# A change to a kernel

A Trainium2 kernel in Tile for eight cores. Each change is traced through the code before it is run; then its result is given, and at the end why.

## The inputs

From the reference program:

~~~python
D_MODEL = 1024
BATCH = 1
SEQ = 2048
DEPTH = 1
HEAD_DIM = 64
N_Q_HEADS = 8
N_KV_HEADS = 2
GROUP = N_Q_HEADS // N_KV_HEADS
ATTN_WIDTH = N_Q_HEADS * HEAD_DIM
KV_WIDTH = N_KV_HEADS * HEAD_DIM
WINDOW = 128
BLOCK = 128
ROT_DIM = HEAD_DIM // 4
ROPE_THETA = 500000.0
CONV_WIDTH = D_MODEL - ATTN_WIDTH
CONV_K = 3
MIX_WIDTH = ATTN_WIDTH + CONV_WIDTH
IN_SPLITS = [ATTN_WIDTH, KV_WIDTH, KV_WIDTH, ATTN_WIDTH,
             CONV_WIDTH, CONV_WIDTH, CONV_WIDTH, CONV_WIDTH]
IN_WIDTH = sum(IN_SPLITS)
EPS = 1e-5
kernel_name = "hybrid_swa_sink_shortconv_block"
_drawn_inputs = setup_float32
def setup_float32(seed: int = 0) -> dict:
    key = jax.random.key(0)
    ks = jax.random.split(key, 8)
    f32 = jnp.float32
    x = jax.random.normal(ks[0], (BATCH, SEQ, D_MODEL), f32)
    norm_g = 1.0 + 0.02 * jax.random.normal(ks[1], (D_MODEL,), f32)
    w_in = jax.random.normal(ks[2], (D_MODEL, IN_WIDTH), f32) * D_MODEL ** -0.5
    sinks = 0.5 * jax.random.normal(ks[3], (N_Q_HEADS,), f32)
    conv_w = jax.random.normal(ks[4], (CONV_K, CONV_WIDTH), f32) * CONV_K ** -0.5
    w_out = jax.random.normal(ks[5], (MIX_WIDTH, D_MODEL), f32) * MIX_WIDTH ** -0.5
    final_g = 1.0 + 0.02 * jax.random.normal(ks[6], (D_MODEL,), f32)
    return {"x": x, "norm_g": norm_g, "w_in": w_in, "sinks": sinks,
            "conv_w": conv_w, "w_out": w_out, "final_g": final_g}
def setup_float32(seed=0):
    import zlib
    import numpy as np
    out = dict(_drawn_inputs(seed))
    spreads = {}
    factors = {'norm_g': 3.397, 'sinks': 64.0, 'final_g': 7.503}
    for name, (base, spread) in spreads.items():
        noise = np.random.default_rng([zlib.crc32(name.encode()), seed]).standard_normal(out[name].shape)
        drawn = base * np.exp(spread * noise) if base else spread * noise
        out[name] = __import__('jax').numpy.asarray(drawn.astype(out[name].dtype))
    for name, factor in factors.items():
        out[name] = (out[name] * factor).astype(out[name].dtype)
    return out
def setup_inputs():
    return {k: jnp.asarray(v).astype(jnp.bfloat16) for k, v in setup_float32(0).items()}
~~~

## The kernel

This version passes the check below.

~~~python
import numpy as np
import ml_dtypes
from contextlib import ExitStack
from concourse import bass, mybir
from concourse.libnrt import PhysicalAddress, logical_to_physical_core_id
from concourse.replica_groups import get_dma_mask_from_physical
BF = mybir.dt.bfloat16
F32 = mybir.dt.float32
ALU = mybir.AluOpType
ACT = mybir.ActivationFunctionType
ET = mybir.EngineType
SEQ, D, NCORE = 2048, 1024, 8
TOK = SEQ // NCORE
KC = D // 128
QC, KCOL, VC, GA, BG, CG, HI, GC = 0, 512, 640, 768, 1280, 1792, 2304, 2816
EPS = 1e-5
NEG = -1e30
def input_shard_spec():
    return {"x": (None, ("core_a", "core_b", "hbm"), None)}
def _tables():
    freq = 500000.0 ** (-np.arange(0, 16, 2, dtype=np.float32) / 16.0)
    rope = np.zeros((NCORE, 128, 2, TOK), np.float32)
    mask = np.zeros((NCORE, 128, 2, 256), np.float32)
    flag = np.ones((NCORE, 128, 1), np.float32)
    flag[0] = 0.0
    qi = np.arange(128)[:, None]
    kj = np.arange(256)[None, :]
    band = (kj > qi) & (kj <= qi + 128)
    for c in range(NCORE):
        pos = (c * TOK + np.arange(TOK)).astype(np.float32)
        ang = pos[None, :] * freq[:, None].astype(np.float32)
        rope[c, :, 0, :] = 1.0
        for h in range(2):
            rope[c, h * 64 : h * 64 + 8, 0] = np.cos(ang)
            rope[c, h * 64 + 8 : h * 64 + 16, 0] = np.cos(ang)
            rope[c, h * 64 : h * 64 + 8, 1] = -np.sin(ang)
            rope[c, h * 64 + 8 : h * 64 + 16, 1] = np.sin(ang)
        for t in range(2):
            ok = band & ((kj >= 128) if (c == 0 and t == 0) else True)
            mask[c, :, t, :] = np.where(ok, 0.0, NEG)
    pairs = np.zeros((128, 2, 128), np.float32)
    for i, n in enumerate((64, 32)):
        pairs[:, i, :] = np.arange(128)[:, None] % n == np.arange(128)[None, :] % n
    sel = np.zeros((16, 4, 128), np.float32)
    for j in range(4):
        for p in range(128):
            h = 2 * j + p // 64
            sel[h, j, p] = sel[8 + h, j, p] = 0.5
    return rope, mask, flag, pairs, sel
def _phys(rank_base, rank):
    return logical_to_physical_core_id(rank_base + rank)
def _route(arm, dst_rank, engines=16):
    base = arm.logical - arm.logical % 8
    dst = _phys(base, dst_rank)
    mask = get_dma_mask_from_physical(int(arm) % 128, dst)
    bits = [b for b in range(16) if mask >> b & 1][:engines]
    pa = PhysicalAddress.from_phys(dst, node_id=arm.node_id_4)
    return dict(pid=pa.pnc, routing_id=pa.rid, dma_engine_mask=sum(1 << b for b in bits))
def _sent_by(arm, src_rank):
    base = arm.logical - arm.logical % 8
    full = bin(get_dma_mask_from_physical(_phys(base, src_rank), int(arm) % 128)).count("1")
    return min(full, 8) if src_rank in FAR else full
NEAR, FAR = (0, 1, 2, 3), (4, 5, 6, 7)
def kernel(tc, ins, outs):
    nc = tc.nc
    x, w_in, w_out = ins["x"], ins["w_in"], ins["w_out"]
    norm_g, sinks, conv_w, final_g = ins["norm_g"], ins["sinks"], ins["conv_w"], ins["final_g"]
    xr = x.rearrange("o s d -> (o s) d")
    outr = outs[0].rearrange("o s d -> (o s) d")
    bf = ml_dtypes.bfloat16
    rope_np, mask_np, flag_np, pair_np, sel_np = _tables()
    rope_d = nc.inline_tensor(rope_np.astype(bf), name="ropetab")
    mask_d = nc.inline_tensor(mask_np.astype(bf), name="masktab")
    flag_d = nc.inline_tensor(flag_np, name="flagtab")
    pair_d = nc.inline_tensor(pair_np, name="pairtab")
    sel_d = nc.inline_tensor(sel_np.astype(bf), name="seltab")
    with ExitStack() as st:
        cst = st.enter_context(tc.tile_pool(name="cst", bufs=1))
        wk = st.enter_context(tc.tile_pool(name="wk", bufs=2))
        ps = st.enter_context(tc.tile_pool(name="ps", bufs=8, space=bass.MemoryType.PSUM))
        def bank(dt=F32):
            return ps.tile([128, 512 if dt == F32 else 1024], dt, name="bank", tag="bank")
        recv1 = cst.tile([128, NCORE, D], BF, name="recv1")
        recv0 = cst.tile([128, NCORE, D], BF, name="recv0")
        HB = cst.tile([128, 3, 128], BF, name="HB")
        UH = cst.tile([128, 4, 2], BF, name="UH")
        cc = st.enter_context(
            tc.collective(
                replica_groups=[list(range(8))],
                shared_outs=[recv1[:], recv0[:], HB[:], UH[:]],
                sems=10,
            )
        )
        S_KV, S_U = cc.sems[0], cc.sems[1]
        S_NEAR, S_FAR = cc.sems[2:6], cc.sems[6:10]
        ident = cst.tile([128, 128], BF, name="ident")
        nc.gpsimd.memset(ident[:], 1.0)
        nc.gpsimd.affine_select(
            out=ident[:], in_=ident[:], compare_op=ALU.is_equal, fill=0.0, base=0, pattern=[[-1, 128]],
            channel_multiplier=1,
        )
        pid = nc.gpsimd.partition_id()
        xs = [cst.tile([128, D], BF, name=f"x{t}") for t in range(2)]
        small = cst.tile([8, 128], BF, name="small")
        smallw = cst.tile([12, 128], BF, name="smallw")
        nc.scalar.dma_start(out=small[:], in_=norm_g.rearrange("(k p) -> k p", p=128))
        nc.sync.dma_start(out=xs[1][:], in_=xr[128:256, :])
        nc.sync.dma_start(out=xs[0][:], in_=xr[0:128, :])
        win = cst.tile([128, KC, 3328], BF, name="win")
        wv = w_in.rearrange("(k p) c -> p k c", p=128)
        flight = []
        def paced(i, depth):
            if len(flight) >= depth:
                tc.add_manual_dep(
                    i.ins, flight[-depth].ins.name,
                    mybir.DependencyInfo(mybir.DependencyClass.Sync, mybir.DependencyReason.DATA),
                    reason="pace",
                )
            flight.append(i)
        def load_w(c0, n, depth=3):
            paced(nc.sync.dma_start(out=win[:, :, c0 : c0 + n], in_=wv[:, :, c0 : c0 + n]), depth)
        load_w(KCOL, 256)
        rope = cst.tile([128, 2, TOK], BF, name="rope")
        nc.gpsimd.dma_start(out=rope[:], in_=rope_d[bass.ds(pid, 1)].rearrange("c p a f -> (c p) a f"))
        mask = cst.tile([128, 2, 256], BF, name="mask")
        nc.gpsimd.dma_start(out=mask[:], in_=mask_d[bass.ds(pid, 1)].rearrange("c p a f -> (c p) a f"))
        flag = cst.tile([128, 1], F32, name="flag")
        nc.gpsimd.dma_start(out=flag[:], in_=flag_d[bass.ds(pid, 1), :, :].rearrange("c p f -> (c p) f"))
        load_w(QC, 256)
        load_w(QC + 256, 256)
        load_w(GA, 256)
        snk = cst.tile([128, 8], BF, name="snk")
        nc.sync.dma_start(out=snk[:], in_=sinks.rearrange("(o h) -> o h", o=1).partition_broadcast(128))
        nc.sync.dma_start(out=smallw[:], in_=conv_w.rearrange("j (t p) -> (j t) p", p=128))
        load_w(GA + 256, 256)
        for half in range(2):
            for base in (CG, HI):
                load_w(base + 256 * half, 256)
        sel = cst.tile([16, 4, 128], BF, name="sel")
        nc.sync.dma_start(out=sel[:], in_=sel_d[:, :, :])
        for half in range(2):
            for base in (GC, BG):
                load_w(base + 256 * half, 256)
        gfin = cst.tile([128, D], BF, name="gfin")
        gfin2 = cst.tile([128, 512], BF, name="gfin2")
        gfin4 = cst.tile([128, 256], BF, name="gfin4")
        pairm = cst.tile([128, 2, 128], F32, name="pairm")
        wout = cst.tile([128, KC, D], BF, name="wout")
        for hf in range(4):
            paced(nc.sync.dma_start(
                out=wout[:, 2 * hf : 2 * hf + 2, :],
                in_=w_out[256 * hf : 256 * hf + 256, :].rearrange("(t p) c -> p t c", p=128),
            ), 4)
        gf = final_g.rearrange("(o h) -> o h", o=1)
        nc.sync.dma_start(out=gfin[:], in_=gf.partition_broadcast(128))
        for n, g in ((2, gfin2), (4, gfin4)):
            w, p = D // n, 128 // n
            for c in range(n):
                nc.sync.dma_start(out=g[c * p : c * p + p, :], in_=gf[:, c * w : c * w + w].partition_broadcast(p))
        nc.sync.dma_start(out=pairm[:], in_=pair_d[:, :, :])
        mhalf = cst.tile([128, 1], F32, name="mhalf")
        nc.gpsimd.memset(mhalf[:], -0.5)
        epsc = cst.tile([128, 1], F32, name="epsc")
        nc.gpsimd.memset(epsc[:], EPS)
        warm = cst.tile([128, 512], BF, name="warm")
        nc.vector.memset(warm[:], 0.0)
        ones = cst.tile([128, 128], F32, name="ones")
        nc.vector.memset(ones[:], 1.0)
        tiny = cst.tile([128, 1], F32, name="tiny")
        mixT = cst.tile([128, KC, TOK], BF, name="mixT")
        xgT = cst.tile([128, KC, TOK], BF, name="xgT")
        xnT = cst.tile([128, KC, TOK], BF, name="xnT")
        KV = cst.tile([128, 2, 3, 128], BF, name="KV")
        qT = cst.tile([128, 4, TOK], BF, name="qT")
        sg = cst.tile([128, 4, TOK], BF, name="sg")
        U = cst.tile([128, 4, 2 + TOK], BF, name="U")
        Y = cst.tile([128, 4, TOK], BF, name="Y")
        us = cst.tile([128, 4, 2], BF, name="us")
        pcol = cst.tile([128, 20], F32, name="pcol")
        nsnk = cst.tile([128, 8], F32, name="nsnk")
        psnk = cst.tile([128, 8], F32, name="psnk")
        msq = cst.tile([128, 2], F32, name="msq")
        rin = cst.tile([128, 2], F32, name="rin")
        nrin = cst.tile([128, 2], F32, name="nrin")
        rb = cst.tile([128, TOK], F32, name="rb")
        st.enter_context(tc.manual_schedule(engines={ET.PE, ET.DVE, ET.Activation}))
        def dummy(n):
            for _ in range(n):
                wb = bank()
                nc.tensor.matmul(wb[:], lhsT=warm[:, 0:128], rhs=warm[:], start=True, stop=True)
        nc.scalar.activation(tiny[:], ones[:, 0:1], ACT.Exp)
        dummy(5)
        tp0 = bank(BF)
        nc.tensor.transpose(tp0[:, 0:8], small[:], ident[0:8, 0:8])
        nc.vector.tensor_copy(pcol[:, 0:8], tp0[:, 0:8])
        tps = {}
        for t in (1, 0):
            tps[t] = bank(BF)
            for k in range(KC):
                nc.tensor.transpose(tps[t][:, k * 128 : (k + 1) * 128], xs[t][:, k * 128 : (k + 1) * 128], ident[:])
        dummy(2)
        for t in (1, 0):
            junk = wk.tile([128, D], BF, name="junk", tag="junk", bufs=2)
            nc.scalar.activation(junk[:], xs[t][:], ACT.Square, scale=1.0 / 32, accum_out=msq[:, t : t + 1])
            nc.gpsimd.tensor_tensor(msq[:, t : t + 1], msq[:, t : t + 1], epsc[:], ALU.add)
            nc.gpsimd.tensor_tensor(rin[:, t : t + 1], msq[:, t : t + 1], mhalf[:], ALU.pow)
        for t in (1, 0):
            nd = 8 if t == 1 else 5
            nc.vector.tensor_tensor(
                xgT[:, 0:nd, t * 128 : (t + 1) * 128],
                tps[t][:, 0 : nd * 128].rearrange("p (k c) -> p k c", k=nd),
                pcol[:, 0:nd].unsqueeze(2).to_broadcast([128, nd, 128]),
                ALU.mult,
            )
            for k in range(nd, 8):
                nc.scalar.activation(
                    xgT[:, k, t * 128 : (t + 1) * 128], tps[t][:, k * 128 : (k + 1) * 128], ACT.Copy,
                    scale=pcol[:, k : k + 1],
                )
        def proj(o, c0, t0=0, t1=TOK, src=xnT):
            for k in range(KC):
                nc.tensor.matmul(
                    o, lhsT=win[:, k, c0 : c0 + 128], rhs=src[:, k, t0:t1], start=(k == 0), stop=(k == KC - 1)
                )
        shuf = [(i ^ 8) if i < 16 else i for i in range(32)]
        def rotate(raw, nj):
            n = nj * TOK
            sh = wk.tile([128, 512], BF, name="sh", tag="sh", bufs=2)
            nc.vector.stream_shuffle(sh[:, 0:n], raw[:, 0:n], shuf)
            v = lambda a: a[:, 0:n].rearrange("p (j t) -> p j t", j=nj)
            tb = lambda i: rope[:, i : i + 1, :].to_broadcast([128, nj, TOK])
            nc.vector.tensor_tensor(v(sh), v(sh), tb(1), ALU.mult)
            nc.vector.tensor_tensor(v(raw), v(raw), tb(0), ALU.mult)
            return sh
        def raw_tile():
            return wk.tile([128, 512], BF, name="raw", tag="raw", bufs=2)
        kp, vp, rp = bank(), bank(), bank()
        proj(kp[:, 0:TOK], KCOL, src=xgT)
        for t in (1, 0):
            dg = wk.tile([128, 128], F32, name="dg")
            nc.scalar.activation(dg[:], ident[:], ACT.Copy, scale=rin[:, t : t + 1])
            nc.tensor.matmul(rp[:, t * 128 : (t + 1) * 128], lhsT=ones[:], rhs=dg[:], start=True, stop=True)
        nc.scalar.copy(rb[:], rp[:, 0:TOK])
        for t in (1, 0):
            for k in range(KC):
                nc.tensor.matmul(
                    vp[:, t * 128 : (t + 1) * 128],
                    lhsT=xgT[:, k, t * 128 : (t + 1) * 128],
                    rhs=win[:, k, VC : VC + 128],
                    start=(k == 0),
                    stop=(k == KC - 1),
                )
            nc.scalar.activation(
                KV[:, t, 2, :], vp[:, t * 128 : (t + 1) * 128], ACT.Copy, scale=rin[:, t : t + 1]
            )
        nc.gpsimd.tensor_tensor(
            xnT[:, 6:8, :], xgT[:, 6:8, :], rb[:].unsqueeze(1).to_broadcast([128, 2, TOK]), ALU.mult
        )
        raw = raw_tile()
        nc.vector.tensor_tensor(raw[:, 0:TOK], kp[:, 0:TOK], rb[:], ALU.mult)
        sh = rotate(raw, 1)
        for z in range(2):
            p = slice(z * 64, z * 64 + 64)
            nc.vector.tensor_tensor(
                KV[p, :, z, :],
                raw[p, 0:TOK].rearrange("p (t c) -> p t c", t=2),
                sh[p, 0:TOK].rearrange("p (t c) -> p t c", t=2),
                ALU.add,
            )
        for z in range(2):
            p, o = slice(z * 64, z * 64 + 64), slice(64 - z * 64, 128 - z * 64)
            nc.vector.tensor_copy(KV[o, :, z, :], KV[p, :, z, :])
        for arm in tc.SwitchCoreId([ET.Pool]):
            cc.remote_dma(HB[:], KV[:, 1], remote_sem=S_KV, **_route(arm, (arm.logical + 1) % 8, 8))
        cc.wait_inc(S_KV, 8, acquire=[HB[:]])
        nc.vector.tensor_scalar(nrin[:], rin[:], -1.0, None, ALU.mult)
        for h in range(2):
            ks = slice(3 * h, 3 * h + 3)
            nc.vector.tensor_tensor(
                xnT[:, ks, :], xgT[:, ks, :], rb[:].unsqueeze(1).to_broadcast([128, 3, TOK]), ALU.mult
            )
        qraw = []
        for g in range(2):
            qp = bank()
            for i in range(2):
                proj(qp[:, i * TOK : (i + 1) * TOK], QC + (2 * g + i) * 128, src=xgT)
            raw = raw_tile()
            nc.scalar.activation(raw[:], qp[:], ACT.Copy, scale=0.125)
            sh = rotate(raw, 2)
            nc.vector.tensor_tensor(
                qT[:, 2 * g : 2 * g + 2, :].rearrange("p j t -> p (j t)"), raw[:], sh[:], ALU.add
            )
        tpw = bank(BF)
        nc.tensor.transpose(tpw[:, 0:12], smallw[:], ident[0:12, 0:12])
        nc.vector.tensor_scalar(pcol[:, 8:20], tpw[:, 0:12], 0.5, None, ALU.mult)
        nc.vector.tensor_scalar(nsnk[:], snk[:], -1.0, None, ALU.mult)
        nc.vector.tensor_copy(psnk[:], snk[:])
        def gate_attn(g):
            gp = bank()
            for i in range(2):
                proj(gp[:, i * TOK : (i + 1) * TOK], GA + (2 * g + i) * 128)
            th = wk.tile([128, 512], BF, name="th", tag="th", bufs=2)
            nc.scalar.activation(th[:], gp[:], ACT.Tanh, scale=0.5)
            nc.vector.scalar_tensor_tensor(
                sg[:, 2 * g : 2 * g + 2, :].rearrange("p j t -> p (j t)"), th[:], 1.0, gp[:], ALU.add, ALU.mult
            )
        class Att:
            pass
        att = []
        for t in range(2):
            a = Att()
            a.sb = {}
            a.PT = {}
            a.rmax = cst.tile([128, 8], F32, name=f"rmax{t}")
            a.nm = cst.tile([128, 8], F32, name=f"nm{t}")
            a.es = cst.tile([128, 8], F32, name=f"es{t}")
            a.den = cst.tile([128, 8], F32, name=f"den{t}")
            a.rden = cst.tile([128, 8], F32, name=f"rden{t}")
            a.rr = cst.tile([128, 16], BF, name=f"rr{t}")
            a.rT = cst.tile([16, 128], BF, name=f"rT{t}")
            a.sm = cst.tile([128, 8, 256], F32, name=f"sm{t}")
            a.P = cst.tile([128, 8, 256], BF, name=f"P{t}")
            a.PT = cst.tile([128, 2, 2, 4, 128], BF, name=f"PT{t}")
            a.sgb = cst.tile([128, 4, 128], BF, name=f"sgb{t}")
            att.append(a)
        def scores_mm(t, g):
            sb = att[t].sb[g] = [bank() for z in range(2)]
            for i in range(2):
                for z in range(2):
                    p = slice(z * 64, z * 64 + 64)
                    q = qT[p, 2 * g + i, t * 128 : (t + 1) * 128]
                    o = sb[z][:, i * 256 : i * 256 + 256]
                    if t == 1:
                        nc.tensor.matmul(
                            o.rearrange("p (b s) -> p b s", b=2), lhsT=q, rhs=KV[p, :, g, :], start=True, stop=True
                        )
                    else:
                        nc.tensor.matmul(o[:, 0:128], lhsT=q, rhs=HB[p, g, :], start=True, stop=True)
                        nc.tensor.matmul(o[:, 128:256], lhsT=q, rhs=KV[p, 0, g, :], start=True, stop=True)
        def scores_max(t, g):
            a = att[t]
            for z in range(2):
                for i in range(2):
                    h = 4 * g + 2 * i + z
                    nc.vector.tensor_tensor_reduce(
                        out=a.sm[:, h, :],
                        in0=a.sb[g][z][:, i * 256 : i * 256 + 256],
                        in1=mask[:, t, :],
                        scale=1.0,
                        scalar=NEG,
                        op0=ALU.add,
                        op1=ALU.max,
                        accum_out=a.rmax[:, h : h + 1],
                    )
            hs = slice(4 * g, 4 * g + 4)
            nc.vector.scalar_tensor_tensor(
                a.nm[:, hs], a.rmax[:, hs], nrin[:, t : t + 1], nsnk[:, hs], ALU.mult, ALU.min
            )
            nc.vector.tensor_tensor(a.es[:, hs], a.nm[:, hs], psnk[:, hs], ALU.add)
        def scores_exp(t, g):
            a = att[t]
            for j in range(4):
                h = 4 * g + j
                nc.scalar.activation(
                    a.P[:, h, :], a.sm[:, h, :], ACT.Exp, bias=a.nm[:, h : h + 1], scale=rin[:, t : t + 1],
                    accum_out=a.den[:, h : h + 1],
                )
            if g == 1:
                nc.scalar.activation(a.es[:], a.es[:], ACT.Exp)
        def denom(t):
            a = att[t]
            nc.vector.tensor_tensor(a.den[:], a.den[:], a.es[:], ALU.add)
            nc.vector.reciprocal(a.rden[:], a.den[:])
            nc.vector.tensor_copy(a.rr[:, 0:8], a.rden[:])
            nc.vector.tensor_tensor(a.rr[:, 8:16], a.rden[:], a.rr[:, 0:8], ALU.subtract)
        def denom_T(t):
            a = att[t]
            tp = bank(BF)
            nc.tensor.transpose(tp[0:16, 0:128], a.rr[:], ident[:])
            nc.scalar.copy(a.rT[:], tp[0:16, 0:128])
        def denom_gate(t):
            a = att[t]
            bc = bank()
            for j in range(4):
                nc.tensor.matmul(
                    bc[:, j * 128 : (j + 1) * 128], lhsT=sel[:, j, :], rhs=a.rT[:], start=True, stop=True
                )
            nc.vector.tensor_tensor(
                a.sgb[:], sg[:, :, t * 128 : (t + 1) * 128], bc[:].rearrange("p (j q) -> p j q", j=4), ALU.mult
            )
        def probs_T(t, g):
            a = att[t]
            tp = bank(BF)
            for b in range(2):
                for j in range(4):
                    o = (b * 4 + j) * 128
                    nc.tensor.transpose(tp[:, o : o + 128], a.P[:, g * 4 + j, b * 128 : (b + 1) * 128], ident[:])
            nc.scalar.copy(a.PT[:, g], tp[:].rearrange("p (b j q) -> p b j q", b=2, j=4))
        def attend(t):
            a = att[t]
            op = bank()
            for g in range(2):
                for b in range(2):
                    for z in range(2):
                        v = HB[:, 2, g * 64 : g * 64 + 64] if t + b == 0 else KV[:, t + b - 1, 2, g * 64 : g * 64 + 64]
                        nc.tensor.matmul(
                            op[z * 64 : z * 64 + 64, g * 256 : g * 256 + 256],
                            lhsT=v,
                            rhs=a.PT[:, g, b].rearrange("p (i z) q -> p z i q", z=2)[:, z],
                            start=(b == 0),
                            stop=(b == 1),
                        )
            nc.vector.tensor_tensor(
                mixT[:, 0:4, t * 128 : (t + 1) * 128], op[:].rearrange("p (j q) -> p j q", j=4), a.sgb[:], ALU.mult
            )
        def conv_in(e):
            cp = bank()
            proj(cp[:, 0:TOK], CG + e * 128)
            proj(cp[:, TOK : 2 * TOK], HI + e * 128)
            return cp
        def conv_u(e, cp):
            cs = wk.tile([128, TOK], BF, name="cs")
            nc.scalar.copy(cs[:], cp[:, 0:TOK])
            nc.vector.tensor_tensor(U[:, e, 2:], cp[:, TOK : 2 * TOK], cs[:], ALU.mult)
        def conv_taps(e):
            n = TOK - 2
            c = 8 + e
            nc.gpsimd.tensor_scalar(Y[:, e, 2:], U[:, e, 2 : 2 + n], pcol[:, c : c + 1], None, ALU.mult)
        def conv_taps2(e):
            n = TOK - 2
            for tap in (1, 2):
                c = 8 + 4 * tap + e
                nc.vector.scalar_tensor_tensor(
                    Y[:, e, 2:], U[:, e, 2 + tap : 2 + tap + n], pcol[:, c : c + 1], Y[:, e, 2:], ALU.mult, ALU.add
                )
        def conv_edge():
            nc.vector.tensor_scalar(U[:, :, 0:2], UH[:], flag[:], None, ALU.mult)
            acc = wk.tile([128, 4, 2], F32, name="acc")
            tmp = wk.tile([128, 4, 2], F32, name="tmp")
            w = lambda j: pcol[:, 8 + 4 * j : 12 + 4 * j].unsqueeze(2).to_broadcast([128, 4, 2])
            nc.vector.tensor_tensor(acc[:], U[:, :, 0:2], w(0), ALU.mult)
            nc.vector.tensor_tensor(tmp[:], U[:, :, 1:3], w(1), ALU.mult)
            nc.vector.tensor_tensor(acc[:], acc[:], tmp[:], ALU.add)
            nc.vector.tensor_tensor(tmp[:], U[:, :, 2:4], w(2), ALU.mult)
            nc.vector.tensor_tensor(Y[:, :, 0:2], acc[:], tmp[:], ALU.add)
        def conv_gate(e, t0, t1):
            gb = bank()
            n = t1 - t0
            for i in range(2):
                proj(gb[:, 2 * i * n : (2 * i + 1) * n], GC + (e + i) * 128, t0, t1)
                proj(gb[:, (2 * i + 1) * n : (2 * i + 2) * n], BG + (e + i) * 128, t0, t1)
            v = gb[:, 0 : 4 * n].rearrange("p (i a c) -> p i a c", i=2, a=2)
            th = wk.tile([128, 2, 128], BF, name="thc")
            nc.scalar.activation(th[:, :, 0:n], v[:, :, 0, :], ACT.Tanh, scale=0.5)
            sc = wk.tile([128, 2, 128], BF, name="sc")
            nc.vector.scalar_tensor_tensor(sc[:, :, 0:n], th[:, :, 0:n], 1.0, v[:, :, 0, :], ALU.add, ALU.mult)
            nc.vector.tensor_tensor(sc[:, :, 0:n], sc[:, :, 0:n], Y[:, e : e + 2, t0:t1], ALU.mult)
            nc.vector.tensor_tensor(mixT[:, 4 + e : 6 + e, t0:t1], v[:, :, 1, :], sc[:, :, 0:n], ALU.mult)
        PIECES = [(128, 128, 1), (0, 64, 2), (64, 32, 4), (96, 32, 4)]
        def landing(i, ranks):
            t0, n, _ = PIECES[i]
            recv = recv1 if t0 >= 128 else recv0
            return recv[t0 % 128 : t0 % 128 + n, ranks, :]
        def rows(i):
            t0, n, _ = PIECES[i]
            return outr.rearrange("(r p) d -> p r d", p=TOK)[t0 : t0 + n]
        def exchange(i, y, stores):
            t0, n, w = PIECES[i]
            for arm in tc.SwitchCoreId([ET.Pool, ET.SP]):
                rank = arm.logical % 8
                if rank or w > 1:
                    sem = S_NEAR[i] if rank in NEAR else S_FAR[i]
                    r = _route(arm, 0, 16 if rank in NEAR else 8)
                    pieces = []
                    for c in range(w):
                        cols = slice(c * D // w, (c + 1) * D // w)
                        dst = bass.Dst(
                            landing(i, rank)[:, cols], rid=r["routing_id"], pnc=r["pid"], write_sem=sem.sem
                        )
                        pieces.append(([y[c * n : c * n + n, :]], [dst]))
                    cc.remote_dma_fused(
                        [bass.RemoteDMATransfer(dma_engine_mask=r["dma_engine_mask"], pieces=pieces)]
                    )
                if rank == 0:
                    for j, far in stores:
                        ranks, sem = (FAR, S_FAR[j]) if far else (NEAR, S_NEAR[j])
                        sl = slice(ranks[0], ranks[-1] + 1)
                        cc.wait_entry_barrier(synchronizes=[landing(j, sl)])
                        cc.wait_inc(
                            sem, sum(_sent_by(arm, r) for r in ranks if r or j), acquire=[landing(j, sl)]
                        )
                        nc.sync.dma_start(out=rows(j)[:, sl, :], in_=landing(j, sl))
        def out_early():
            t = 1
            s2 = wk.tile([128, 2], F32, name="s2")
            jk = wk.tile([128, D], BF, name="junk2", tag="junk", bufs=2)
            ob = [bank(), bank()]
            for n in range(2):
                sl = slice(n * 512, (n + 1) * 512)
                nc.tensor.matmul(ob[n][:], lhsT=ident[:], rhs=xs[t][:, sl], start=True, stop=False)
                for k in range(KC):
                    nc.tensor.matmul(
                        ob[n][:], lhsT=mixT[:, k, t * 128 : (t + 1) * 128], rhs=wout[:, k, sl],
                        start=False, stop=(k == KC - 1),
                    )
                nc.scalar.activation(jk[:, sl], ob[n][:], ACT.Square, scale=1.0 / 32, accum_out=s2[:, n : n + 1])
            return ob, s2
        def out_early2(ob, s2):
            ms = wk.tile([128, 1], F32, name="ms")
            nc.vector.tensor_scalar(ms[:], s2[:, 0:1], s2[:, 1:2], EPS, ALU.add, ALU.add)
            r = wk.tile([128, 1], F32, name="rout")
            nc.gpsimd.tensor_tensor(r[:], ms[:], mhalf[:], ALU.pow)
            y = recv1[:, 0, :]
            for n in range(2):
                sl = slice(n * 512, (n + 1) * 512)
                nc.vector.scalar_tensor_tensor(y[:, sl], ob[n][:], r[:], gfin[:, sl], ALU.mult, ALU.mult)
            return y
        def out_late(i):
            t0, n, w = PIECES[i]
            f = D // w
            ob = bank()
            for k in range(-1, KC):
                for c in range(w):
                    cols = slice(c * f, c * f + f)
                    if k < 0:
                        l, rh = ident[:, t0 : t0 + n], xs[0][:, cols]
                    else:
                        l, rh = mixT[:, k, t0 : t0 + n], wout[:, k, cols]
                    nc.tensor.matmul(ob[c * n : c * n + n, 0:f], lhsT=l, rhs=rh, start=(k < 0), stop=(k == KC - 1))
            jk = wk.tile([128, 512], BF, name="junk3", tag="junk", bufs=2)
            s = wk.tile([128, 1], F32, name="s")
            nc.scalar.activation(jk[:, 0:f], ob[:, 0:f], ACT.Square, scale=1.0 / 32, accum_out=s[:])
            return ob, s
        def out_late2(i, ob, s):
            t0, n, w = PIECES[i]
            f = D // w
            pb = bank()
            nc.tensor.matmul(pb[:, 0:1], lhsT=pairm[:, w // 4, :], rhs=s[:], start=True, stop=True)
            ms = wk.tile([128, 1], F32, name="ms")
            nc.vector.tensor_scalar(ms[:], pb[:, 0:1], EPS, None, ALU.add)
            r = wk.tile([128, 1], F32, name="rout")
            nc.gpsimd.tensor_tensor(r[:], ms[:], mhalf[:], ALU.pow)
            y = cst.tile([128, f], BF, name=f"y0{i}")
            nc.vector.scalar_tensor_tensor(
                y[:], ob[:, 0:f], r[:], (gfin2 if w == 2 else gfin4)[:], ALU.mult, ALU.mult
            )
            return y
        gate_attn(0)
        gate_attn(1)
        scores_mm(1, 0)
        scores_mm(1, 1)
        scores_max(1, 0)
        scores_max(1, 1)
        c0 = conv_in(0)
        scores_exp(1, 0)
        scores_mm(0, 0)
        conv_u(0, c0)
        scores_max(0, 0)
        scores_exp(1, 1)
        c1 = conv_in(1)
        scores_mm(0, 1)
        denom(1)
        scores_max(0, 1)
        conv_u(1, c1)
        c2 = conv_in(2)
        probs_T(1, 0)
        probs_T(1, 1)
        denom_T(1)
        scores_exp(0, 0)
        conv_u(2, c2)
        conv_taps(0)
        conv_taps(1)
        c3 = conv_in(3)
        denom_gate(1)
        attend(1)
        conv_taps2(0)
        conv_taps2(1)
        conv_u(3, c3)
        nc.vector.tensor_copy(us[:], U[:, :, TOK : TOK + 2])
        for arm in tc.SwitchCoreId([ET.Pool]):
            cc.remote_dma(UH[:], us[:], remote_sem=S_U, **_route(arm, (arm.logical + 1) % 8, 8))
        cc.wait_inc(S_U, 8, acquire=[UH[:]])
        conv_taps(2)
        conv_taps(3)
        scores_exp(0, 1)
        conv_gate(0, 128, 256)
        denom(0)
        conv_taps2(2)
        conv_taps2(3)
        probs_T(0, 0)
        conv_gate(2, 128, 256)
        probs_T(0, 1)
        denom_T(0)
        o1 = out_early()
        denom_gate(0)
        conv_edge()
        attend(0)
        y1 = out_early2(*o1)
        exchange(0, y1, [])
        conv_gate(0, 0, 64)
        conv_gate(2, 0, 64)
        o2 = out_late(1)
        conv_gate(0, 64, 128)
        y2 = out_late2(1, *o2)
        exchange(1, y2, [(0, 0)])
        conv_gate(2, 64, 128)
        o3 = out_late(2)
        o4 = out_late(3)
        y3 = out_late2(2, *o3)
        exchange(2, y3, [(0, 1), (1, 0)])
        y4 = out_late2(3, *o4)
        exchange(3, y4, [(2, 0), (1, 1), (3, 0), (2, 1), (3, 1)])
~~~

## The check

Each version is built for the chip and then run in the instruction-level simulator with its race detector on. The run must end, and the outputs must be finite and agree with the reference within bounds. A version can fail by a data race, a semaphore race, a deadlock, NaN or inf, wrong values, a read of memory that it has not written, or a refusal by the build. The simulator fills memory that was never written with NaN and refuses most reads of bytes that still belong to an earlier tile. Tile gives a tile its slot at its first write; tiles of one tag take their slots in the order in which the code first writes them, while other ready work may be reordered; a deadlock over slots is found when the kernel is built.

## Change 1, to the kernel above

~~~diff
--- before.py
+++ after.py
@@ -80,19 +80,18 @@
         ps = st.enter_context(tc.tile_pool(name="ps", bufs=8, space=bass.MemoryType.PSUM))
         def bank(dt=F32):
             return ps.tile([128, 512 if dt == F32 else 1024], dt, name="bank", tag="bank")
-        recv1 = cst.tile([128, NCORE, D], BF, name="recv1")
-        recv0 = cst.tile([128, NCORE, D], BF, name="recv0")
+        recv = [cst.tile([128, NCORE, D], BF, name=f"recv{t}") for t in range(2)]
         HB = cst.tile([128, 3, 128], BF, name="HB")
         UH = cst.tile([128, 4, 2], BF, name="UH")
         cc = st.enter_context(
             tc.collective(
                 replica_groups=[list(range(8))],
-                shared_outs=[recv1[:], recv0[:], HB[:], UH[:]],
-                sems=10,
+                shared_outs=[recv[1][:], recv[0][:], HB[:], UH[:]],
+                sems=12,
             )
         )
         S_KV, S_U = cc.sems[0], cc.sems[1]
-        S_NEAR, S_FAR = cc.sems[2:6], cc.sems[6:10]
+        S_NEAR, S_FAR = cc.sems[2:7], cc.sems[7:12]
         ident = cst.tile([128, 128], BF, name="ident")
         nc.gpsimd.memset(ident[:], 1.0)
         nc.gpsimd.affine_select(
@@ -141,7 +140,6 @@
         for half in range(2):
             for base in (GC, BG):
                 load_w(base + 256 * half, 256)
-        gfin = cst.tile([128, D], BF, name="gfin")
         gfin2 = cst.tile([128, 512], BF, name="gfin2")
         gfin4 = cst.tile([128, 256], BF, name="gfin4")
         pairm = cst.tile([128, 2, 128], F32, name="pairm")
@@ -152,7 +150,6 @@
                 in_=w_out[256 * hf : 256 * hf + 256, :].rearrange("(t p) c -> p t c", p=128),
             ), 4)
         gf = final_g.rearrange("(o h) -> o h", o=1)
-        nc.sync.dma_start(out=gfin[:], in_=gf.partition_broadcast(128))
         for n, g in ((2, gfin2), (4, gfin4)):
             w, p = D // n, 128 // n
             for c in range(n):
@@ -223,12 +220,12 @@
                     o, lhsT=win[:, k, c0 : c0 + 128], rhs=src[:, k, t0:t1], start=(k == 0), stop=(k == KC - 1)
                 )
         shuf = [(i ^ 8) if i < 16 else i for i in range(32)]
-        def rotate(raw, nj):
-            n = nj * TOK
+        def rotate(raw, nj, t0, t1):
+            n = nj * (t1 - t0)
             sh = wk.tile([128, 512], BF, name="sh", tag="sh", bufs=2)
             nc.vector.stream_shuffle(sh[:, 0:n], raw[:, 0:n], shuf)
             v = lambda a: a[:, 0:n].rearrange("p (j t) -> p j t", j=nj)
-            tb = lambda i: rope[:, i : i + 1, :].to_broadcast([128, nj, TOK])
+            tb = lambda i: rope[:, i : i + 1, t0:t1].to_broadcast([128, nj, t1 - t0])
             nc.vector.tensor_tensor(v(sh), v(sh), tb(1), ALU.mult)
             nc.vector.tensor_tensor(v(raw), v(raw), tb(0), ALU.mult)
             return sh
@@ -258,7 +255,7 @@
         )
         raw = raw_tile()
         nc.vector.tensor_tensor(raw[:, 0:TOK], kp[:, 0:TOK], rb[:], ALU.mult)
-        sh = rotate(raw, 1)
+        sh = rotate(raw, 1, 0, TOK)
         for z in range(2):
             p = slice(z * 64, z * 64 + 64)
             nc.vector.tensor_tensor(
@@ -279,31 +276,34 @@
             nc.vector.tensor_tensor(
                 xnT[:, ks, :], xgT[:, ks, :], rb[:].unsqueeze(1).to_broadcast([128, 3, TOK]), ALU.mult
             )
-        qraw = []
-        for g in range(2):
+        def query(t):
             qp = bank()
-            for i in range(2):
-                proj(qp[:, i * TOK : (i + 1) * TOK], QC + (2 * g + i) * 128, src=xgT)
+            for j in range(4):
+                proj(qp[:, j * 128 : (j + 1) * 128], QC + j * 128, t * 128, t * 128 + 128, src=xgT)
             raw = raw_tile()
             nc.scalar.activation(raw[:], qp[:], ACT.Copy, scale=0.125)
-            sh = rotate(raw, 2)
-            nc.vector.tensor_tensor(
-                qT[:, 2 * g : 2 * g + 2, :].rearrange("p j t -> p (j t)"), raw[:], sh[:], ALU.add
-            )
+            return raw
+        def query_rope(t, raw):
+            sh = rotate(raw, 4, t * 128, t * 128 + 128)
+            v = lambda a: a[:].rearrange("p (j t) -> p j t", j=4)
+            nc.vector.tensor_tensor(qT[:, :, t * 128 : t * 128 + 128], v(raw), v(sh), ALU.add)
+        raw1 = query(1)
+        raw0 = query(0)
+        query_rope(1, raw1)
         tpw = bank(BF)
         nc.tensor.transpose(tpw[:, 0:12], smallw[:], ident[0:12, 0:12])
         nc.vector.tensor_scalar(pcol[:, 8:20], tpw[:, 0:12], 0.5, None, ALU.mult)
         nc.vector.tensor_scalar(nsnk[:], snk[:], -1.0, None, ALU.mult)
         nc.vector.tensor_copy(psnk[:], snk[:])
-        def gate_attn(g):
+        def gate_attn(t):
+            tk = slice(t * 128, t * 128 + 128)
             gp = bank()
-            for i in range(2):
-                proj(gp[:, i * TOK : (i + 1) * TOK], GA + (2 * g + i) * 128)
+            for j in range(4):
+                proj(gp[:, j * 128 : (j + 1) * 128], GA + j * 128, t * 128, t * 128 + 128)
             th = wk.tile([128, 512], BF, name="th", tag="th", bufs=2)
             nc.scalar.activation(th[:], gp[:], ACT.Tanh, scale=0.5)
-            nc.vector.scalar_tensor_tensor(
-                sg[:, 2 * g : 2 * g + 2, :].rearrange("p j t -> p (j t)"), th[:], 1.0, gp[:], ALU.add, ALU.mult
-            )
+            v = lambda a: a[:].rearrange("p (j t) -> p j t", j=4)
+            return lambda: nc.vector.scalar_tensor_tensor(sg[:, :, tk], v(th), 1.0, v(gp), ALU.add, ALU.mult)
         class Att:
             pass
         att = []
@@ -413,25 +413,29 @@
             nc.vector.tensor_tensor(
                 mixT[:, 0:4, t * 128 : (t + 1) * 128], op[:].rearrange("p (j q) -> p j q", j=4), a.sgb[:], ALU.mult
             )
-        def conv_in(e):
+        SPAN = [(0, 126), (126, 256)]
+        def conv_in(e, t):
+            t0, t1 = SPAN[t]
             cp = bank()
-            proj(cp[:, 0:TOK], CG + e * 128)
-            proj(cp[:, TOK : 2 * TOK], HI + e * 128)
-            return cp
-        def conv_u(e, cp):
-            cs = wk.tile([128, TOK], BF, name="cs")
-            nc.scalar.copy(cs[:], cp[:, 0:TOK])
-            nc.vector.tensor_tensor(U[:, e, 2:], cp[:, TOK : 2 * TOK], cs[:], ALU.mult)
-        def conv_taps(e):
-            n = TOK - 2
-            c = 8 + e
-            nc.gpsimd.tensor_scalar(Y[:, e, 2:], U[:, e, 2 : 2 + n], pcol[:, c : c + 1], None, ALU.mult)
-        def conv_taps2(e):
-            n = TOK - 2
+            proj(cp[:, 0 : t1 - t0], CG + e * 128, t0, t1)
+            proj(cp[:, 256 : 256 + t1 - t0], HI + e * 128, t0, t1)
+            cs = wk.tile([128, 130], BF, name="cs", tag="cs", bufs=4)
+            nc.scalar.copy(cs[:, 0 : t1 - t0], cp[:, 0 : t1 - t0])
+            return cp, cs
+        def conv_u(e, t, cp, cs):
+            t0, t1 = SPAN[t]
+            nc.vector.tensor_tensor(
+                U[:, e, 2 + t0 : 2 + t1], cp[:, 256 : 256 + t1 - t0], cs[:, 0 : t1 - t0], ALU.mult
+            )
+        def conv_tap0(e, t):
+            a, b = (128, 256) if t else (2, 128)
+            nc.gpsimd.tensor_scalar(Y[:, e, a:b], U[:, e, a:b], pcol[:, 8 + e : 9 + e], None, ALU.mult)
+        def conv_taps(e, t):
+            a, b = (128, 256) if t else (2, 128)
             for tap in (1, 2):
                 c = 8 + 4 * tap + e
                 nc.vector.scalar_tensor_tensor(
-                    Y[:, e, 2:], U[:, e, 2 + tap : 2 + tap + n], pcol[:, c : c + 1], Y[:, e, 2:], ALU.mult, ALU.add
+                    Y[:, e, a:b], U[:, e, a + tap : b + tap], pcol[:, c : c + 1], Y[:, e, a:b], ALU.mult, ALU.add
                 )
         def conv_edge():
             nc.vector.tensor_scalar(U[:, :, 0:2], UH[:], flag[:], None, ALU.mult)
@@ -443,24 +447,26 @@
             nc.vector.tensor_tensor(acc[:], acc[:], tmp[:], ALU.add)
             nc.vector.tensor_tensor(tmp[:], U[:, :, 2:4], w(2), ALU.mult)
             nc.vector.tensor_tensor(Y[:, :, 0:2], acc[:], tmp[:], ALU.add)
-        def conv_gate(e, t0, t1):
+        def conv_gate(es, t0, t1):
             gb = bank()
-            n = t1 - t0
-            for i in range(2):
-                proj(gb[:, 2 * i * n : (2 * i + 1) * n], GC + (e + i) * 128, t0, t1)
-                proj(gb[:, (2 * i + 1) * n : (2 * i + 2) * n], BG + (e + i) * 128, t0, t1)
-            v = gb[:, 0 : 4 * n].rearrange("p (i a c) -> p i a c", i=2, a=2)
-            th = wk.tile([128, 2, 128], BF, name="thc")
-            nc.scalar.activation(th[:, :, 0:n], v[:, :, 0, :], ACT.Tanh, scale=0.5)
-            sc = wk.tile([128, 2, 128], BF, name="sc")
-            nc.vector.scalar_tensor_tensor(sc[:, :, 0:n], th[:, :, 0:n], 1.0, v[:, :, 0, :], ALU.add, ALU.mult)
-            nc.vector.tensor_tensor(sc[:, :, 0:n], sc[:, :, 0:n], Y[:, e : e + 2, t0:t1], ALU.mult)
-            nc.vector.tensor_tensor(mixT[:, 4 + e : 6 + e, t0:t1], v[:, :, 1, :], sc[:, :, 0:n], ALU.mult)
-        PIECES = [(128, 128, 1), (0, 64, 2), (64, 32, 4), (96, 32, 4)]
+            n, m = t1 - t0, len(es)
+            for a, base in ((0, GC), (1, BG)):
+                for i, e in enumerate(es):
+                    o = (a * m + i) * n
+                    proj(gb[:, o : o + n], base + e * 128, t0, t1)
+            v = gb[:, 0 : 2 * m * n].rearrange("p (a i c) -> p a i c", a=2, i=m)
+            th = wk.tile([128, m, n], BF, name="thc", tag="thc", bufs=2)
+            nc.scalar.activation(th[:], v[:, 0], ACT.Tanh, scale=0.5)
+            def rest():
+                sc = wk.tile([128, m, n], BF, name="sc", tag="sc", bufs=2)
+                nc.vector.scalar_tensor_tensor(sc[:], th[:], 1.0, v[:, 0], ALU.add, ALU.mult)
+                nc.vector.tensor_tensor(sc[:], sc[:], Y[:, es[0] : es[-1] + 1, t0:t1], ALU.mult)
+                nc.vector.tensor_tensor(mixT[:, 4 + es[0] : 5 + es[-1], t0:t1], v[:, 1], sc[:], ALU.mult)
+            return rest
+        PIECES = [(128, 64, 2), (192, 64, 2), (0, 64, 2), (64, 32, 4), (96, 32, 4)]
         def landing(i, ranks):
             t0, n, _ = PIECES[i]
-            recv = recv1 if t0 >= 128 else recv0
-            return recv[t0 % 128 : t0 % 128 + n, ranks, :]
+            return recv[t0 // 128][t0 % 128 : t0 % 128 + n, ranks, :]
         def rows(i):
             t0, n, _ = PIECES[i]
             return outr.rearrange("(r p) d -> p r d", p=TOK)[t0 : t0 + n]
@@ -468,7 +474,7 @@
             t0, n, w = PIECES[i]
             for arm in tc.SwitchCoreId([ET.Pool, ET.SP]):
                 rank = arm.logical % 8
-                if rank or w > 1:
+                if rank:
                     sem = S_NEAR[i] if rank in NEAR else S_FAR[i]
                     r = _route(arm, 0, 16 if rank in NEAR else 8)
                     pieces = []
@@ -481,41 +487,14 @@
                     cc.remote_dma_fused(
                         [bass.RemoteDMATransfer(dma_engine_mask=r["dma_engine_mask"], pieces=pieces)]
                     )
-                if rank == 0:
+                else:
                     for j, far in stores:
                         ranks, sem = (FAR, S_FAR[j]) if far else (NEAR, S_NEAR[j])
                         sl = slice(ranks[0], ranks[-1] + 1)
                         cc.wait_entry_barrier(synchronizes=[landing(j, sl)])
-                        cc.wait_inc(
-                            sem, sum(_sent_by(arm, r) for r in ranks if r or j), acquire=[landing(j, sl)]
-                        )
+                        cc.wait_inc(sem, sum(_sent_by(arm, r) for r in ranks if r), acquire=[landing(j, sl)])
                         nc.sync.dma_start(out=rows(j)[:, sl, :], in_=landing(j, sl))
-        def out_early():
-            t = 1
-            s2 = wk.tile([128, 2], F32, name="s2")
-            jk = wk.tile([128, D], BF, name="junk2", tag="junk", bufs=2)
-            ob = [bank(), bank()]
-            for n in range(2):
-                sl = slice(n * 512, (n + 1) * 512)
-                nc.tensor.matmul(ob[n][:], lhsT=ident[:], rhs=xs[t][:, sl], start=True, stop=False)
-                for k in range(KC):
-                    nc.tensor.matmul(
-                        ob[n][:], lhsT=mixT[:, k, t * 128 : (t + 1) * 128], rhs=wout[:, k, sl],
-                        start=False, stop=(k == KC - 1),
-                    )
-                nc.scalar.activation(jk[:, sl], ob[n][:], ACT.Square, scale=1.0 / 32, accum_out=s2[:, n : n + 1])
-            return ob, s2
-        def out_early2(ob, s2):
-            ms = wk.tile([128, 1], F32, name="ms")
-            nc.vector.tensor_scalar(ms[:], s2[:, 0:1], s2[:, 1:2], EPS, ALU.add, ALU.add)
-            r = wk.tile([128, 1], F32, name="rout")
-            nc.gpsimd.tensor_tensor(r[:], ms[:], mhalf[:], ALU.pow)
-            y = recv1[:, 0, :]
-            for n in range(2):
-                sl = slice(n * 512, (n + 1) * 512)
-                nc.vector.scalar_tensor_tensor(y[:, sl], ob[n][:], r[:], gfin[:, sl], ALU.mult, ALU.mult)
-            return y
-        def out_late(i):
+        def output(i):
             t0, n, w = PIECES[i]
             f = D // w
             ob = bank()
@@ -523,7 +502,7 @@
                 for c in range(w):
                     cols = slice(c * f, c * f + f)
                     if k < 0:
-                        l, rh = ident[:, t0 : t0 + n], xs[0][:, cols]
+                        l, rh = ident[:, t0 % 128 : t0 % 128 + n], xs[t0 // 128][:, cols]
                     else:
                         l, rh = mixT[:, k, t0 : t0 + n], wout[:, k, cols]
                     nc.tensor.matmul(ob[c * n : c * n + n, 0:f], lhsT=l, rhs=rh, start=(k < 0), stop=(k == KC - 1))
@@ -531,7 +510,7 @@
             s = wk.tile([128, 1], F32, name="s")
             nc.scalar.activation(jk[:, 0:f], ob[:, 0:f], ACT.Square, scale=1.0 / 32, accum_out=s[:])
             return ob, s
-        def out_late2(i, ob, s):
+        def output2(i, ob, s):
             t0, n, w = PIECES[i]
             f = D // w
             pb = bank()
@@ -540,73 +519,97 @@
             nc.vector.tensor_scalar(ms[:], pb[:, 0:1], EPS, None, ALU.add)
             r = wk.tile([128, 1], F32, name="rout")
             nc.gpsimd.tensor_tensor(r[:], ms[:], mhalf[:], ALU.pow)
-            y = cst.tile([128, f], BF, name=f"y0{i}")
+            y = cst.tile([128, f], BF, name=f"y{i}")
             nc.vector.scalar_tensor_tensor(
                 y[:], ob[:, 0:f], r[:], (gfin2 if w == 2 else gfin4)[:], ALU.mult, ALU.mult
             )
             return y
-        gate_attn(0)
-        gate_attn(1)
+        def own_rows(i, y, copy):
+            t0, n, w = PIECES[i]
+            f = D // w
+            for c in range(w):
+                copy(landing(i, 0)[:, c * f : c * f + f], y[c * n : c * n + n, :])
+        sg1 = gate_attn(1)
         scores_mm(1, 0)
         scores_mm(1, 1)
+        sg1()
         scores_max(1, 0)
+        sg0 = gate_attn(0)
+        scores_exp(1, 0)
+        cu = [conv_in(0, 1), conv_in(1, 1)]
         scores_max(1, 1)
-        c0 = conv_in(0)
-        scores_exp(1, 0)
+        sg0()
+        query_rope(0, raw0)
+        conv_u(0, 1, *cu[0])
+        conv_u(1, 1, *cu[1])
+        scores_exp(1, 1)
+        cu = [conv_in(2, 1), conv_in(3, 1)]
+        conv_u(2, 1, *cu[0])
+        conv_u(3, 1, *cu[1])
+        nc.vector.tensor_copy(us[:], U[:, :, TOK : TOK + 2])
+        for e in range(4):
+            conv_tap0(e, 1)
         scores_mm(0, 0)
-        conv_u(0, c0)
+        scores_mm(0, 1)
+        for arm in tc.SwitchCoreId([ET.Pool]):
+            cc.remote_dma(UH[:], us[:], remote_sem=S_U, **_route(arm, (arm.logical + 1) % 8, 8))
+        cc.wait_inc(S_U, 8, acquire=[UH[:]])
+        denom(1)
         scores_max(0, 0)
-        scores_exp(1, 1)
-        c1 = conv_in(1)
-        scores_mm(0, 1)
-        denom(1)
-        scores_max(0, 1)
-        conv_u(1, c1)
-        c2 = conv_in(2)
         probs_T(1, 0)
         probs_T(1, 1)
         denom_T(1)
+        for e in range(2):
+            conv_taps(e, 1)
+        g1 = conv_gate((0, 1), 128, 256)
         scores_exp(0, 0)
-        conv_u(2, c2)
-        conv_taps(0)
-        conv_taps(1)
-        c3 = conv_in(3)
+        g1()
+        scores_max(0, 1)
         denom_gate(1)
         attend(1)
-        conv_taps2(0)
-        conv_taps2(1)
-        conv_u(3, c3)
-        nc.vector.tensor_copy(us[:], U[:, :, TOK : TOK + 2])
-        for arm in tc.SwitchCoreId([ET.Pool]):
-            cc.remote_dma(UH[:], us[:], remote_sem=S_U, **_route(arm, (arm.logical + 1) % 8, 8))
-        cc.wait_inc(S_U, 8, acquire=[UH[:]])
-        conv_taps(2)
-        conv_taps(3)
+        cu = [conv_in(0, 0), conv_in(1, 0)]
+        conv_u(0, 0, *cu[0])
+        conv_u(1, 0, *cu[1])
+        for e in range(2, 4):
+            conv_taps(e, 1)
+        g1 = conv_gate((2, 3), 128, 256)
+        g1()
         scores_exp(0, 1)
-        conv_gate(0, 128, 256)
+        cu = [conv_in(2, 0), conv_in(3, 0)]
+        conv_u(2, 0, *cu[0])
+        conv_u(3, 0, *cu[1])
+        for e in range(4):
+            conv_tap0(e, 0)
         denom(0)
-        conv_taps2(2)
-        conv_taps2(3)
+        o0 = output(0)
+        for e in range(4):
+            conv_taps(e, 0)
+        conv_edge()
         probs_T(0, 0)
-        conv_gate(2, 128, 256)
+        y0 = output2(0, *o0)
+        exchange(0, y0, [])
+        o1 = output(1)
+        own_rows(0, y0, nc.scalar.copy)
         probs_T(0, 1)
         denom_T(0)
-        o1 = out_early()
+        y1 = output2(1, *o1)
+        exchange(1, y1, [(0, 0), (0, 1)])
         denom_gate(0)
-        conv_edge()
         attend(0)
-        y1 = out_early2(*o1)
-        exchange(0, y1, [])
-        conv_gate(0, 0, 64)
-        conv_gate(2, 0, 64)
-        o2 = out_late(1)
-        conv_gate(0, 64, 128)
-        y2 = out_late2(1, *o2)
-        exchange(1, y2, [(0, 0)])
-        conv_gate(2, 64, 128)
-        o3 = out_late(2)
-        o4 = out_late(3)
-        y3 = out_late2(2, *o3)
-        exchange(2, y3, [(0, 1), (1, 0)])
-        y4 = out_late2(3, *o4)
-        exchange(3, y4, [(2, 0), (1, 1), (3, 0), (2, 1), (3, 1)])
+        ga = conv_gate((0, 1, 2, 3), 0, 64)
+        own_rows(1, y1, nc.scalar.copy)
+        ga()
+        o2 = output(2)
+        gb = conv_gate((0, 1, 2, 3), 64, 128)
+        y2 = output2(2, *o2)
+        exchange(2, y2, [(1, 0), (1, 1)])
+        gb()
+        o3 = output(3)
+        o4 = output(4)
+        own_rows(2, y2, nc.scalar.copy)
+        y3 = output2(3, *o3)
+        exchange(3, y3, [(2, 0), (2, 1)])
+        y4 = output2(4, *o4)
+        own_rows(3, y3, nc.scalar.copy)
+        own_rows(4, y4, nc.vector.tensor_copy)
+        exchange(4, y4, [(3, 0), (3, 1), (4, 0), (4, 1)])
~~~

### Trace

1. Hunks in order.
   - `recv` becomes a two-entry list. `sems=12`, with `S_NEAR` = 2:7 and `S_FAR` = 7:12.
   - `gfin` and its DMA go.
   - `rotate` takes `t0, t1`.
   - Queries go per token half through `query`/`query_rope` (tags raw, sh).
   - `gate_attn` goes per half and returns its DVE part.
   - Conv is split by `SPAN`; cs has bufs=4; tap functions are renamed.
   - `conv_gate` takes a tuple and returns `rest` (tags thc, sc).
   - There are five `PIECES`. Rank 0 no longer sends to itself.
   - `out_early` and `out_early2` go; `output`/`output2` serve all pieces; `own_rows` is new.
   - The closing schedule is rewritten.

2. Semaphores: indices 0, 1, 2–6 and 7–11 make 12, and piece i runs 0..4, so no index is shared. A sender with w=2 issues one fused transfer with two pieces, as pieces of width 2 already did, and the wait counts engines through `_sent_by`. Rank 0 sends nothing now, and the sum says `if r`, so NEAR counts ranks 1, 2, 3 and FAR counts 4..7. The totals agree.

3. Who fills rank 0's own slot? Formerly the self-send or `y = recv1[:, 0, :]`; now `own_rows` writes `landing(i, 0)`. Stores against copies:
   - (0,0) in exchange(1), after own_rows(0).
   - (1,0) in exchange(2), after own_rows(1).
   - (2,0) in exchange(3), after own_rows(2).
   - (3,0) and (4,0) in exchange(4), after own_rows(3) and own_rows(4).

   Each copy precedes its store in code, so Tile sees write then read. Remote writers use slot `rank`, 1..7, hence disjoint bytes. On other cores the copy fills a slot nobody reads there.

4. Are the copies legal? Piece 0, c=1: input partitions 64:128 and output 0:64, columns 512:1024. Piece 4, c=3: input 96:128, output recv[0] 96:128, columns 768:1024. All starts are multiples of 32, both sides are bf16 SBUF, with one tensor input each. A move between partition halves already occurs in `KV[o, :, z, :]` from `KV[p, :, z, :]`. Legal on ScalarE and VectorE.

5. Queries: `proj(qp[:, j*128...], QC + j*128, t*128, t*128+128)` for j=0..3 fills 512 fp32, one bank. In `rotate`, n = 4·128 = 512, and `rope[:, i:i+1, t0:t1]` broadcasts to [128,4,128]. K passes 0, TOK with nj=1, n=256. raw has two slots: K's raw has its last read in the KV adds; raw1 and raw0 then occupy both, and no fourth raw follows. `qT` t=1 is written before scores_mm(1,0); t=0 by `query_rope(0, raw0)` before scores_mm(0,0). In time.

6. Gates: sg layout [j, token] matches the old 2g+i. `sg1()` and `sg0()` both precede `denom_gate(1)`. th needs two slots at most and has two.

7. Conv spans. t=1: 130 tokens from 126; cp columns 0:130 and 256:386; `U` 128:258. t=0: 126 tokens; `U` 2:128. Together 2:258, no hole. Taps t=1: Y 128:256 reads U 128:258. Taps t=0: Y 2:128 reads U 2:130, where 128 and 129 came from span 1. `conv_edge` reads U 0:4 after all t=0 conv_u calls and writes Y 0:2. `us` takes U 256:258 after all four t=1 conv_u calls. Could the HI start flag destroy CG's result in the same bank? The Trainium skill's PSUM page says `first_mm` clears bits and not data, and CG's eight matmuls are finished by then. Data survives.

8. `conv_gate`, m=2, n=128: offsets 0, 128, 256, 384, viewed as (a i c). m=4, n=64: a=0 at 0..255, a=1 at 256..511. `Y[:, 0:4]` and `mixT[:, 4:8]` match shape [128,4,64]. Each DVE instruction has at most one PSUM input. `ga()` comes before output(2) and `gb()` before output(3).

9. `output` for t0=192: `ident[:, 64:128]` picks rows 64..127 of xs[1], tokens 192..255. w=2 opens two groups in one bank, at partitions 0:64 and 64:128. That page gives the zero region as bank × quadrants written, so neither clears the other; w=4 uses one quadrant each. Pieces 0 and 1 need mixT t=1: attend(1) fills 0:4, and both g1() calls fill 4:8, all earlier. `pairm[:, w // 4]` gives modulus 64 or 32, and `gfin2`/`gfin4` match. The removed `gfin` has no reader left.

10. Does PE run out of banks under the fixed order? Live banks: gp1 makes 1, the t=1 scores 5, sg1() 4, scores_max(1,0) 2, gp0 3, two conv_in 5, scores_max(1,1) 3, sg0() 2, conv_u 0. Next two conv, released; t=0 scores 4; scores_max(0,0) 2; a transpose or gb makes 3; scores_max(0,1) leaves 0. Late: ob3, ob4 and pb make 3. The peak of 5 is below 8. Tag s holds two (o3, o4) of 2; cs two of 4; thc one of 2. No slot cycle.

11. Cross-engine cycles? DVE order: scores_max(1,0) precedes exp(1,0); scores_max(1,1) precedes exp(1,1), then denom(1). conv_taps(e,0) waits for Pool's conv_tap0(e,0), which needs conv_u(e,0), earlier in DVE order. PE: pb of piece 0 follows probs_T(0,0), whose P came from scores_exp(0,0). All point backward.

12. Cross-core: rank 0's waits in exchange(j) are for pieces sent in an earlier exchange, except (4,·), sent in the same one by other arms. Those need rank 0 for its KV and UH sends, both earlier. How the builder places these waits on Pool or SP is not printed.

13. Space: gfin frees 2048 B per partition. Output tiles go from 1024+512+512 to 3·1024+2·512, adding 2048 B. cs goes from 2·512 to 4·260, before padding. Negligible growth.

14. Weighing: no step leaves a fault. The riskiest new access is the local write of slot 0 beside remote arrivals and stores; `own_rows` preceding the store in code, with disjoint `landing(i, rank)` slots, closes it. The forecast is that the version should pass.

Verdict before the run: it passes the check (chance of passing: 83 in 100).

### Result

The version passed the check.

## Why change 1 passed

A near version read memory that it had not written, or went out of bounds:

~~~text
concourse.bass_interp.WorkerFailure: Worker process crashed during simulation: 1 (exit code 1)
Worker 1 raised RuntimeError: Attempt to read data for sbuf tensor recv1_104 (id: 7) accessed memory that's partially uninitialized
~~~

From that version to this one:

~~~diff
--- before.py
+++ after.py
@@ -588,5 +588,5 @@
         probs_T(0, 0)
         y0 = output2(0, *o0)
-        exchange(0, y0, [(0, 0), (0, 1)])
+        exchange(0, y0, [])
         o1 = output(1)
         own_rows(0, y0, nc.scalar.copy)
@@ -594,5 +594,5 @@
         denom_T(0)
         y1 = output2(1, *o1)
-        exchange(1, y1, [(1, 0), (1, 1)])
+        exchange(1, y1, [(0, 0), (0, 1)])
         denom_gate(0)
         attend(0)
@@ -603,5 +603,5 @@
         gb = conv_gate((0, 1, 2, 3), 64, 128)
         y2 = output2(2, *o2)
-        exchange(2, y2, [(2, 0)])
+        exchange(2, y2, [(1, 0), (1, 1)])
         gb()
         o3 = output(3)
@@ -609,7 +609,7 @@
         own_rows(2, y2, nc.scalar.copy)
         y3 = output2(3, *o3)
-        exchange(3, y3, [(2, 1), (3, 0)])
+        exchange(3, y3, [(2, 0), (2, 1)])
         y4 = output2(4, *o4)
         own_rows(3, y3, nc.scalar.copy)
         own_rows(4, y4, nc.vector.tensor_copy)
-        exchange(4, y4, [(3, 1), (4, 0), (4, 1)])
+        exchange(4, y4, [(3, 0), (3, 1), (4, 0), (4, 1)])
~~~

`exchange` stores `landing(j, sl)` with `sl` covering 0:4 for the NEAR half. Slots 1 to 3 of that block are filled by peers. Slot 0 is no longer filled by a self-send (`if rank or w > 1` became `if rank`) or by `y = recv1[:, 0, :]`, so only `own_rows` writes it. The `wait_inc` total covers only peers, so it cannot vouch for slot 0.

The passing schedule puts each NEAR store after its copy in code order: `exchange(1, y1, [(0, 0), (0, 1)])` follows `own_rows(0, y0, nc.scalar.copy)`. Likewise (1, 0), (2, 0), (3, 0) and (4, 0) follow `own_rows` of 1, 2, 3 and 4. Tile then orders the store behind the write.

The near version named (0, 0) in `exchange(0, ...)` and (1, 0) in `exchange(1, ...)`, each before its copy. Its message, "recv1_104 ... partially uninitialized", fits three slots landed and slot 0 unwritten. It names no instruction, and nothing printed ties worker 1 to a rank, but rank 0's stores are the only reads of the `recv` tiles, so the instruction is the store of piece 0 or of piece 1. Its (2, 0) and (3, 0) have the same fault in `recv0`, which the run did not reach. Tile takes its dependencies from the access history as the code is traced, so it orders a read only behind writes already traced. The refusal is the checker's. On a chip (not run) the store would take whatever bytes slot 0 held before the copy.

The trace in hindsight. The forecast was right. Step 3 decided it: it lists each NEAR store against its `own_rows` copy, and the near version breaks exactly that order for pieces 0 to 3. Step 12 left open how the waits are placed on Pool or SP. By default `cc.wait_inc` itself executes nothing and holds no engine, and this core's later accesses to its `acquire=` buffers, here the stores, wait for the count, so for the stores that doubt closes. Step 13 did not work out the padding; the build accepted the space. The pass shows the bank order of step 10 builds, and settles nothing about the chip.

To carry over. When a change replaces a self-send by a local copy into a landing buffer, check for every store of that buffer that the local copy stands earlier in the code, because the semaphore total counts only the peers.
